# A change to a kernel

A Trainium2 kernel in Tile for eight cores. Each change is traced through the code before it is run; then its result is given, and at the end why.

## The inputs

From the reference program:

~~~python
D_MODEL = 2048
BATCH = 1
SEQ = 512
DEPTH = 2
SB_HEADS = 8
SB_HEAD_DIM = 128
SB_WIDTH = SB_HEADS * SB_HEAD_DIM
POOL_WINDOWS = (2, 4, 8, 16)
POOL_GROUPS = len(POOL_WINDOWS)
POOL_WIDTH = D_MODEL - SB_WIDTH
POOL_GROUP_DIM = POOL_WIDTH // POOL_GROUPS
MIX_WIDTH = SB_WIDTH + POOL_WIDTH
EVEN_IN = 4 * SB_WIDTH + 2 * POOL_WIDTH
BLOCK_Q = 128
RWKV_HEAD_DIM = 64
RWKV_HEADS = D_MODEL // RWKV_HEAD_DIM
DECAY_LORA = 96
ICLR_LORA = 96
GN_EPS = 64e-5
L2_EPS = 1e-12
LN_EPS = 1e-5
DEEPNORM_ALPHA = (2 * DEPTH) ** 0.25
DEEPNORM_BETA = (8 * DEPTH) ** -0.25
N_EVEN = (DEPTH + 1) // 2
N_ODD = DEPTH // 2
kernel_name = "hybrid_stickbreak_pool_rwkv7"
_drawn_inputs = setup_float32
def setup_float32(seed: int = 0) -> dict:
    key = jax.random.key(0)
    ks = list(jax.random.split(key, 32))
    f32 = jnp.float32
    def nrm(i, shape, scale):
        return scale * jax.random.normal(ks[i], shape, f32)
    def unif(i, shape, lo, hi):
        return jax.random.uniform(ks[i], shape, f32, lo, hi)
    D = D_MODEL
    H, N = RWKV_HEADS, RWKV_HEAD_DIM
    return {
        'x': nrm(0, (BATCH, SEQ, D), 1.0),
        'ev_w_in': nrm(1, (N_EVEN, D, EVEN_IN), D ** -0.5),
        'ev_w_pool': nrm(2, (N_EVEN, POOL_GROUPS, POOL_GROUP_DIM, POOL_GROUP_DIM), POOL_GROUP_DIM ** -0.5),
        'ev_pool_scale': 1.0 + nrm(3, (N_EVEN, POOL_WIDTH), 0.1),
        'ev_w_out': nrm(4, (N_EVEN, MIX_WIDTH, D), DEEPNORM_BETA * MIX_WIDTH ** -0.5),
        'od_mu': unif(5, (N_ODD, 6, D), 0.0, 1.0),
        'od_w_r': nrm(6, (N_ODD, D, D), D ** -0.5),
        'od_w_k': nrm(7, (N_ODD, D, D), D ** -0.5),
        'od_w_v': nrm(8, (N_ODD, D, D), D ** -0.5),
        'od_w_g': nrm(9, (N_ODD, D, D), D ** -0.5),
        'od_w0': unif(10, (N_ODD, D), -6.0, 1.0),
        'od_w1': nrm(11, (N_ODD, D, DECAY_LORA), D ** -0.5),
        'od_w2': nrm(12, (N_ODD, DECAY_LORA, D), 0.5 * DECAY_LORA ** -0.5),
        'od_a0': nrm(13, (N_ODD, D), 0.1),
        'od_a1': nrm(14, (N_ODD, D, ICLR_LORA), D ** -0.5),
        'od_a2': nrm(15, (N_ODD, ICLR_LORA, D), 0.5 * ICLR_LORA ** -0.5),
        'od_k_k': 0.85 + nrm(16, (N_ODD, D), 0.05),
        'od_k_a': 1.0 + nrm(17, (N_ODD, D), 0.05),
        'od_r_k': nrm(18, (N_ODD, H, N), 0.1),
        'od_gn_w': 1.0 + nrm(19, (N_ODD, D), 0.05),
        'od_gn_b': nrm(20, (N_ODD, D), 0.02),
        'od_w_o': nrm(21, (N_ODD, D, D), DEEPNORM_BETA * D ** -0.5),
        'ln_g': 1.0 + nrm(22, (DEPTH, D), 0.02),
        'ln_b': nrm(23, (DEPTH, D), 0.02),
    }
def setup_float32(seed=0):
    import zlib
    import numpy as np
    out = dict(_drawn_inputs(seed))
    spreads = {}
    factors = {'ev_pool_scale': 4.506,
     'od_w1': 8.0,
     'od_w2': 8.0,
     'od_a0': 8.0,
     'od_k_k': 38.881,
     'od_k_a': 6.398,
     'od_gn_w': 7.106,
     'od_gn_b': 26.939}
    for name, (base, spread) in spreads.items():
        noise = np.random.default_rng([zlib.crc32(name.encode()), seed]).standard_normal(out[name].shape)
        drawn = base * np.exp(spread * noise) if base else spread * noise
        out[name] = __import__('jax').numpy.asarray(drawn.astype(out[name].dtype))
    for name, factor in factors.items():
        out[name] = (out[name] * factor).astype(out[name].dtype)
    return out
def setup_inputs():
    return {k: jnp.asarray(v).astype(jnp.bfloat16) for k, v in setup_float32(0).items()}
~~~

## The kernel

This version passes the check below. Parts that the changes do not touch are left out, as marked.

~~~python
import math
from collections import deque
from contextlib import ExitStack
from concourse import mybir
import concourse.bass as bass
BF = mybir.dt.bfloat16
F32 = mybir.dt.float32
I32 = mybir.dt.int32
I16 = mybir.dt.int16
ACT = mybir.ActivationFunctionType
ALU = mybir.AluOpType
RG = [list(range(8))]
ALPHA = 4.0 ** 0.25
LN_EPS = 1e-5
GN_EPS = 64e-5
C0 = math.exp(-0.5) / 2.0
ds = bass.ds
CORES = ("core_a", "core_b", "hbm")
def input_shard_spec():
    spec = {
        "ev_w_pool": (None, ("core_a", "core_b"), None, "hbm"),
        "ev_pool_scale": (None, CORES),
# ... lines 23 to 36 left out
    return spec
def bc(ap, n):
    p, f = ap.shape
    return ap.unsqueeze(1).to_broadcast([p, n, f])
def kernel(tc, ins, outs):
    nc = tc.nc
    pid = nc.partition_id()
    V, S, G, T = nc.vector, nc.scalar, nc.gpsimd, nc.tensor
    with ExitStack() as es:
        cst = es.enter_context(tc.sbuf_pool(name="cst", bufs=1))
        ps = es.enter_context(tc.psum_pool(name="ps", bufs=1))
        def pt(dtype=F32, tag="ps", bufs=5):
            return ps.tile([128, 512] if dtype == F32 else [128, 1024], dtype, tag=tag, bufs=bufs, name="pst")
        def pj():
            return pt(F32, "pj", 3)
        def ag(o, i, stream):
            with tc.collective(replica_groups=RG, shared_outs=[o], sems=1, stream=stream) as cc:
                (r,) = cc.sems
                n = cc.remote_dma_broadcast_einops(o, i, remote_sem=r, repeat="R p f -> S p R f")
                cc.wait_inc(r, n, acquire=[o])
        def a2a(o, i, stream):
            with tc.collective(replica_groups=RG, shared_outs=[o], sems=1, stream=stream) as cc:
                (r,) = cc.sems
                n = cc.remote_dma_broadcast_einops(o, i, remote_sem=r, rearrange="R p S f -> S p R f")
                cc.wait_inc(r, n, acquire=[o])
        l0 = tc.sbuf_pool(name="l0", bufs=1)
        p0 = l0.__enter__()
        cnt = p0.tile([128, 16], F32, name="cnt")
        G.iota(cnt[:], pattern=[[1, 16]], base=1, channel_multiplier=0, allow_small_or_imprecise_dtypes=True)
        x = ins["x"][0]
        xr = cst.tile([128, 4, 2048], BF, tag="b0", name="xr")
        xview = x.rearrange("(a p) d -> p a d", p=128)
        win = ins["ev_w_in"][0].rearrange("(k p) n -> p k n", p=128)
        w4 = cst.tile([128, 4, 16, 128], BF, tag="b1", name="w4")
        wq, wk, wv, wga = [w4[:, i] for i in range(4)]
        wu = p0.tile([128, 16, 256], BF, name="wu")
        wgb = p0.tile([128, 16, 128], BF, name="wgb")
        grp = pid // 2
        def ldx(j):
            nc.sync.dma_start(out=xr[:, :, 512 * j:512 * j + 512], in_=xview[:, :, 512 * j:512 * j + 512])
        ldx(0)
        ldx(1)
        nc.sync.dma_start(out=wq, in_=win[:, :, ds(pid * 128, 128)])
        ldx(2)
        nc.sync.dma_start(out=wk, in_=win[:, :, ds(pid * 128 + 1024, 128)])
        ldx(3)
        nc.sync.dma_start(out=wv, in_=win[:, :, ds(pid * 128 + 2048, 128)])
        nc.sync.dma_start(out=wga, in_=win[:, :, ds(pid * 128 + 3072, 128)])
        nc.sync.dma_start(out=wu[:], in_=win[:, :, ds(grp * 256 + 4096, 256)])
        nc.sync.dma_start(out=wgb[:], in_=win[:, :, ds(pid * 128 + 5120, 128)])
        prow = cst.tile([32, 128], BF, name="prow")
        V.memset(prow[:], 0.0)
        rows = {}
        nrow = [0]
        def prm(name, src, n):
            rows[name] = nrow[0]
            nc.sync.dma_start(out=prow[nrow[0]:nrow[0] + n, :], in_=src)
            nrow[0] += n
        prm("mu", ins["od_mu"][0].rearrange("m (a f) -> (m a) f", a=2), 12)
        for nm in ["od_w0", "od_a0", "od_k_k", "od_k_a", "od_gn_w", "od_gn_b"]:
            prm(nm, ins[nm][:, :].rearrange("o (a f) -> (o a) f", a=2), 2)
        prm("od_r_k", ins["od_r_k"][0].flatten().rearrange("(a f) -> a f", a=2), 2)
        prm("g0", ins["ln_g"][0:1].rearrange("o (a f) -> (o a) f", a=2), 2)
        prm("b0", ins["ln_b"][0:1].rearrange("o (a f) -> (o a) f", a=2), 2)
        prm("ps", ins["ev_pool_scale"][0:1, :], 1)
        wpool = p0.tile([128, 2, 128], BF, name="wpool")
        nc.sync.dma_start(out=wpool[:], in_=ins["ev_w_pool"][0][0].rearrange("(i p) d -> p i d", p=128))
        gb = cst.tile([128, 2, 2, 256], BF, name="gb")
        for i, nm in enumerate(["ln_g", "ln_b"]):
            nc.sync.dma_start(out=gb[:, i, :, :], in_=ins[nm][:, :].unsqueeze(0).to_broadcast([128, 2, 256]))
        ident = cst.tile([128, 128], BF, name="ident")
        onesb = cst.tile([128, 128], BF, name="onesb")
        nones = cst.tile([128, 128], BF, name="nones")
        ntri = cst.tile([128, 128], BF, name="ntri")
# ... lines 111 to 114 left out
        xo = cst.tile([128, 4, 256], BF, name="xo")
        nc.sync.dma_start(out=xo[:], in_=xview[:, :, ds(pid * 256, 256)])
        wout = cst.tile([128, 16, 256], BF, tag="wo", name="wout")
        nc.sync.dma_start(out=wout[:], in_=ins["ev_w_out"][0].rearrange("(k p) n -> p k n", p=128))
        w1 = cst.tile([128, 2, 2, 96], BF, name="w1")
        nc.sync.dma_start(out=w1[:, 0, :, :], in_=ins["od_w1"][0].rearrange("(a p) n -> p a n", p=128))
        nc.sync.dma_start(out=w1[:, 1, :, :], in_=ins["od_a1"][0].rearrange("(a p) n -> p a n", p=128))
        w2 = cst.tile([96, 2, 256], BF, name="w2")
# ... lines 123 to 125 left out
        def ldw(eng, nm, tag=None):
            wl[nm] = cst.tile([128, 16, 256], BF, tag=tag or "t_" + nm, name="t_" + nm)
            eng.dma_start(out=wl[nm][:], in_=ins[nm][0].rearrange("(k p) n -> p k n", p=128))
        ldw(nc.sync, "od_w_k")
        tab = p0.tile([128, 8, 4], F32, name="tab")
# ... lines 131 to 135 left out
        gsel = p0.tile([128, 4], F32, name="gsel")
# ... lines 137 to 140 left out
        xT = cst.tile([128, 16, 512], BF, tag="b2", name="xT")
        def trx(kt):
            pq = pt(BF)
            for a in range(4):
                T.transpose(pq[:, 128 * a:128 * a + 128], xr[:, a, 128 * kt:128 * kt + 128], ident[:])
            if kt % 2 == 0:
                V.tensor_copy(xT[:, kt, :], pq[:, 0:512])
            else:
                S.copy(xT[:, kt, :], pq[:, 0:512])
        oq = pj()
        ok = pj()
        def qk(o, w, r):
            for kt in r:
                T.matmul(o[:], w[:, kt, :], xT[:, kt, :], start=(kt == 0), stop=(kt == 15))
# ... lines 155 to 164 left out
        qT = p0.tile([128, 512], BF, name="qT")
        S.activation(qT[:], oq[:], ACT.Copy, scale=128.0 ** -0.5)
        qk(ok, wk, range(12, 16))
        kT = p0.tile([128, 512], BF, name="kT")
        V.tensor_copy(kT[:], ok[:])
        def proj(w, c0=0):
            o = pj()
            for kt in range(16):
                T.matmul(o[:], w[:, kt, c0:c0 + 128], xT[:, kt, :], start=(kt == 0), stop=(kt == 15))
            return o
        vv = p0.tile([128, 4, 128], BF, name="vv")
        vt0 = p0.tile([128, 512], BF, name="vt0")
# ... lines 177 to 183 left out
        sp = p0.tile([128, 4, 512], BF, name="sp")
        for j in range(4):
# ... lines 186 to 190 left out
            d = sp[:, j, 128 * j:128 * j + 128]
            G.affine_select(out=d, in_=d, pattern=[[1, 128]], compare_op=ALU.is_gt, fill=0.0, base=0, channel_multiplier=-1)
        pooled = p0.tile([128, 2, 512], BF, name="pooled")
        def pool_group(i):
            uo = proj(wu, 128 * i)
            u = p0.tile([128, 512], F32, name="u")
            acc = p0.tile([128, 512], F32, name="accA")
            acc2 = p0.tile([128, 512], F32, name="accB")
            V.tensor_copy(u[:], uo[:])
            V.tensor_copy(acc[:, 0:1], u[:, 0:1])
            V.tensor_tensor(acc[:, 1:512], u[:, 1:512], u[:, 0:511], ALU.add)
            cur, nxt = acc, acc2
            for k in range(1, 4):
                sh = 2 ** k
                V.tensor_copy(nxt[:, 0:sh], cur[:, 0:sh])
                V.scalar_tensor_tensor(nxt[:, sh:512], cur[:, 0:512 - sh], gsel[:, k - 1:k], cur[:, sh:512], ALU.mult, ALU.add)
                cur, nxt = nxt, cur
            V.tensor_tensor(nxt[:, 0:16], cur[:, 0:16], cnt[:], ALU.mult)
            V.tensor_tensor(pooled[:, i, 0:16], nxt[:, 0:16], u[:, 0:16], ALU.subtract)
            V.scalar_tensor_tensor(pooled[:, i, 16:512], cur[:, 16:512], rw, u[:, 16:512], ALU.mult, ALU.subtract)
        mo = p0.tile([128, 2, 512], BF, name="mo")
        th = p0.tile([128, 512], F32, name="th")
        sg = p0.tile([128, 2, 512], F32, name="sg")
        ga = proj(wga)
        S.activation(th[:], ga[:], ACT.Tanh, scale=0.5)
        wt = p0.tile([128, 4, 512], BF, name="wt")
        for j in range(4):
            n = 512 - 128 * j
            z = zp[j]
            T.matmul(z[:, 0:n], ntri[:], sp[:, j, 128 * j:512], start=False, stop=(j == 3), skip_group_check=True)
            for j2 in range(j + 1, 4):
                T.matmul(z[:, 128 * (j2 - j):n], nones[:], sp[:, j2, 128 * j2:512], start=False, stop=(j2 == 3), skip_group_check=True)
            S.activation(wt[:, j, 128 * j:512], z[:, 0:n], ACT.Exp)
            d = wt[:, j, 128 * j:128 * j + 128]
            G.affine_select(out=d, in_=d, pattern=[[1, 128]], compare_op=ALU.is_gt, fill=0.0, base=0, channel_multiplier=-1)
        oa = pj()
        for j in range(4):
            T.matmul(oa[:, 128 * j:512], vv[:, j, :], wt[:, j, 128 * j:512], start=(j == 0), stop=(j == 3), skip_group_check=True)
        V.scalar_tensor_tensor(sg[:, 0, :], th[:], 1.0, ga[:], ALU.add, ALU.mult)
        V.scalar_tensor_tensor(mo[:, 0, :], oa[:], 0.5, sg[:, 0, :], ALU.mult, ALU.mult)
        mixT = [p0.tile([128, 8, 512], BF, name="mixT%d" % i) for i in range(2)]
        ag(mixT[0][:], mo[:, 0, :], "a")
        pool_group(0)
        pool_group(1)
        pp = pt(BF)
        T.transpose(pp[:, 0:32], prow[:], ident[0:32, 0:32])
        par = cst.tile([128, 32], F32, name="par")
        V.tensor_copy(par[:], pp[:, 0:32])
        def pc(name, j=0):
            r = rows[name] + j
            return par[:, r:r + 1]
        def mu(m, j):
            return pc("mu", 2 * m + j)
        der = cst.tile([128, 32], F32, name="der")
        nder = [0]
        def derive(name, n, *args):
            k = nder[0]
            nder[0] += n
            r = rows[name]
            V.tensor_scalar(der[:, k:k + n], par[:, r:r + n], *args)
            return [der[:, k + i:k + i + 1] for i in range(n)]
        (psh,) = derive("ps", 1, 0.5, None, ALU.mult)
        gbp = proj(wgb)
        mx = pj()
        for i in range(2):
            T.matmul(mx[:], wpool[:, i, :], pooled[:, i, :], start=(i == 0), stop=(i == 1))
        th2 = p0.tile([128, 512], F32, name="th2")
        S.activation(th2[:], gbp[:], ACT.Tanh, scale=0.5)
        V.scalar_tensor_tensor(sg[:, 1, :], th2[:], 1.0, gbp[:], ALU.add, ALU.mult)
        V.scalar_tensor_tensor(mo[:, 1, :], mx[:], psh, sg[:, 1, :], ALU.mult, ALU.mult)
        with tc.manual_schedule(engines={mybir.EngineType.Pool}):
            ag(mixT[1][:], mo[:, 1, :], "b")
            ldw(G, "od_w_v")
            ldw(G, "od_w_r")
            ldw(G, "od_w_g")
        w0h = derive("od_w0", 2, 0.5, None, ALU.mult)
        a0h = derive("od_a0", 2, 0.5, None, ALU.mult)
        kah = derive("od_k_a", 2, 0.5, None, ALU.mult)
        kac = derive("od_k_a", 2, -0.5, 1.0, ALU.mult, ALU.add)
        nkk = derive("od_k_k", 2, -0.5, None, ALU.mult)
        gwh = derive("od_gn_w", 2, 0.5, None, ALU.mult)
        gbh = derive("od_gn_b", 2, 0.5, None, ALU.mult)
        gneps = cst.tile([128, 1], F32, name="gneps")
        G.memset(gneps[:], GN_EPS)
        w1m = cst.tile([128, 2, 2, 96], BF, name="w1m")
        for i, m in enumerate([1, 4]):
            for j in range(2):
                V.tensor_scalar(w1m[:, i, j, :], w1[:, i, j, :], mu(m, j), None, ALU.mult)
        bones = cst.tile([128, 128], BF, name="bones")
        boneh = cst.tile([128, 128], BF, name="boneh")
        bonem = cst.tile([128, 128], BF, name="bonem")
        cmat = cst.tile([128, 128], BF, name="cmat")
        for t, v in ((bones, 1.0), (boneh, 0.5), (bonem, 1.0 / 64)):
            G.memset(t[:], 0.0)
            G.memset(t[0:64, 0:64], v)
            G.memset(t[64:128, 64:128], v)
        V.tensor_tensor(cmat[:], ident[:], bonem[:], ALU.subtract)
        ones32 = cst.tile([128, 128], F32, name="ones32")
        G.memset(ones32[:], 1.0)
        ip = cst.tile([128, 32], I32, name="ip")
        jf = cst.tile([128, 32], I32, name="jf")
# ... lines 292 to 294 left out
        gtl = cst.tile([128, 2, 32], F32, name="gtl")
        V.tensor_tensor(gtl[:, 0, :], ip[:], jf[:], ALU.is_gt)
        V.tensor_tensor(gtl[:, 1, :], jf[:], ip[:], ALU.is_gt)
        V.tensor_tensor(ip[:], ip[:], jf[:], ALU.bitwise_xor)
        yy = cst.tile([128, 2, 32], F32, name="yy")
        for i in range(2):
            V.tensor_tensor(yy[:, i, :], ip[:], gtl[:, i, :], ALU.mult)
        Ip = cst.tile([128, 32], BF, name="Ip")
        V.tensor_scalar(Ip[:], ip[:], 0, None, ALU.is_equal)
        mstr = cst.tile([128, 32], I16, name="mstr")
        V.tensor_scalar(mstr[:], yy[:, 1, :], 1.0, None, ALU.is_ge)
        ge = cst.tile([128, 6, 32], F32, name="ge")
        lvlL = cst.tile([128, 5, 32], I16, name="lvlL")
# ... lines 308 to 310 left out
        lvU0 = cst.tile([128, 32], I16, name="lvU0")
        V.tensor_scalar(ge[:, 0, :], yy[:, 1, :], 2.0, None, ALU.is_ge)
        V.tensor_tensor(lvU0[:], mstr[:], ge[:, 0, :], ALU.subtract)
        NTb = [cst.tile([128, 8, 128], BF, name="NTb%d" % j) for j in range(2)]
        mstrb = cst.tile([128, 32], BF, name="mstrb")
        V.tensor_copy(mstrb[:], mstr[:])
        NTp = [cst.tile([128, 8, 32], BF, name="NTp%d" % j) for j in range(2)]
        Tp = [cst.tile([128, 8, 32], BF, name="Tp%d" % j) for j in range(2)]
        TTp = [cst.tile([128, 8, 32], BF, name="TTp%d" % j) for j in range(2)]
        T11 = [cst.tile([64, 8, 64], BF, name="T11%d" % j) for j in range(2)]
        TT = [cst.tile([128, 8, 128], BF, name="TT%d" % j) for j in range(2)]
# ... lines 322 to 326 left out
        def out_proj_ln(pool, nm, phases, w, resid, stream):
            yp = [pt() for _ in range(4)]
            nph = len(phases)
            for ph, kts in enumerate(phases):
                last = ph == nph - 1
                def mm(a, i, f, k):
                    T.matmul(yp[a][:, 0:256], f(a), w[:, k, :], start=(ph == 0 and i == 0), stop=(last and i == len(kts) - 1))
                if last:
                    for a in range(4):
                        for i, (f, k) in enumerate(kts):
                            mm(a, i, f, k)
                else:
                    for i, (f, k) in enumerate(kts):
                        for a in range(4):
                            mm(a, i, f, k)
            s = pool.tile([128, 4, 256], F32, tag="lp", name=nm + "s")
            st = pool.tile([128, 8], F32, name=nm + "st")
            junk = pool.tile([128, 256], F32, name=nm + "junk")
            for a in range(4):
                V.scalar_tensor_tensor(s[:, a, :], resid[:, a, :], ALPHA, yp[a][:, 0:256], ALU.mult, ALU.add, accum_out=st[:, a:a + 1])
                S.activation(junk[:], s[:, a, :], ACT.Square, accum_out=st[:, 4 + a:5 + a])
            sta = pool.tile([128, 8, 8], F32, name=nm + "sta")
            ag(sta[:], st[:], stream)
            tot = pool.tile([128, 8], F32, name=nm + "tot")
            V.tensor_reduce(tot[:], sta[:].rearrange("p r f -> p f r"), mybir.AxisListType.X, ALU.add)
            V.tensor_scalar(tot[:], tot[:], 1.0 / 2048, None, ALU.mult)
            m2 = pool.tile([128, 4], F32, name=nm + "m2")
            V.tensor_tensor(m2[:], tot[:, 0:4], tot[:, 0:4], ALU.mult)
            V.scalar_tensor_tensor(m2[:], tot[:, 4:8], LN_EPS, m2[:], ALU.add, ALU.subtract)
            rs = pool.tile([128, 4], F32, name=nm + "rs")
            S.activation(rs[:], m2[:], ACT.Abs_reciprocal_sqrt)
            return s, tot, rs
        phases = [[((lambda a, r=r, i=i: mixT[i][:, r, 128 * a:128 * a + 128]), 8 * i + r) for r in range(8)] for i in range(2)]
        s0, tot0, rs0 = out_proj_ln(p0, "y0", phases, wout, xo, "c")
        xn = cst.tile([128, 4, 256], BF, name="xn")
        pq2 = [pt(BF) for _ in range(2)]
        for a in range(4):
            V.tensor_scalar(xn[:, a, :], s0[:, a, :], tot0[:, a:a + 1], rs0[:, a:a + 1], ALU.subtract, ALU.mult)
            for j in range(2):
                T.transpose(pq2[j][:, 128 * a:128 * a + 128], xn[:, a, 128 * j:128 * j + 128], ident[:])
        xc = cst.tile([128, 2, 512], BF, name="xc")
        xx = cst.tile([128, 2, 512], BF, name="xx")
        for j in range(2):
            S.activation(xc[:, j, :], pq2[j][:, 0:512], ACT.Identity, scale=pc("g0", j), bias=pc("b0", j))
            V.tensor_tensor(xx[:, j, 1:512], xc[:, j, 0:511], xc[:, j, 1:512], ALU.subtract)
            V.tensor_scalar(xx[:, j, 0:1], xc[:, j, 0:1], -1.0, None, ALU.mult)
        l0.__exit__(None, None, None)
        p1 = es.enter_context(tc.sbuf_pool(name="l1", bufs=1))
        lp = p1.tile([128, 8, 2, 64], F32, tag="lp", name="lp")
        V.memset(lp[96:128, :, :, :], 0.0)
        for i in range(2):
            h = pt()
            for j in range(2):
                T.matmul(h[0:96, :], w1[:, i, j, :], xc[:, j, :], start=(j == 0), stop=False)
                T.matmul(h[0:96, :], w1m[:, i, j, :], xx[:, j, :], start=False, stop=(j == 1))
            S.copy(lp[0:96, :, i, :], h[0:96, :].rearrange("p (s t) -> p s t", s=8))
        lr = cst.tile([128, 8, 128], F32, tag="lr", name="lr")
        gath = {}
        mks = {}
        def mix(nm, m):
            mk = p1.tile([128, 2, 512], BF, tag="mk", bufs=4, name="mk_" + nm)
            for j in range(2):
                V.tensor_scalar(mk[:, j, :], xx[:, j, :], mu(m, j), None, ALU.mult)
                V.tensor_tensor(mk[:, j, :], mk[:, j, :], xc[:, j, :], ALU.add)
            mks[nm] = mk
        def ag2(o, i, stream):
            with tc.collective(replica_groups=RG, shared_outs=[o], sems=2, stream=stream) as cc:
                n = [cc.remote_dma_broadcast_einops(o[:, j], i[:, j, :], remote_sem=cc.sems[j], repeat="R p f -> S p R f") for j in range(2)]
                for j in range(2):
                    cc.wait_inc(cc.sems[j], n[j], acquire=[o[:, j]])
        def mix_ag(nm, stream, tag):
            gath[nm] = cst.tile([128, 2, 8, 512], BF, tag=tag, name="g_" + nm)
            ag2(gath[nm][:], mks[nm][:], stream)
        ls = p1.tile([128, 128], F32, name="ls")
        lh = p1.tile([128, 128], BF, name="lh")
        lha = cst.tile([128, 8, 128], BF, name="lha")
        with tc.manual_schedule(engines={mybir.EngineType.Pool}):
            mix("k", 2)
            gath["k"] = cst.tile([128, 2, 8, 512], BF, tag="b0", name="g_k")
            ag(gath["k"][:, 0], mks["k"][:, 0, :], "e0")
            a2a(lr[:], lp[:].rearrange("p s i t -> p s (i t)"), "d")
            ag(gath["k"][:, 1], mks["k"][:, 1, :], "e1")
            V.tensor_reduce(ls[:], lr[:].rearrange("p r f -> p f r"), mybir.AxisListType.X, ALU.add)
            S.activation(lh[:, 0:64], ls[:, 0:64], ACT.Tanh)
            V.tensor_copy(lh[:, 64:128], ls[:, 64:128])
            mix("v", 3)
            mix("r", 0)
            mix("g", 5)
            ag(lha[:], lh[:], "d")
            mix_ag("v", "f", "b1")
            mix_ag("r", "g", "b2")
            ldw(G, "od_w_o", "wo")
            mix_ag("g", "h", "b0")
        x1r = cst.tile([128, 4, 256], F32, name="x1r")
        def lora(i, j):
            h = pt()
            T.matmul(h[:], w2[:, i, 128 * j:128 * j + 128], lha[0:96, :, 64 * i:64 * i + 64], start=True, stop=True)
            return h
        def f2(nm, dt=F32, tag=None):
            return p1.tile([128, 2, 512], dt, tag=tag or nm, name=nm)
        def c4(ap):
            return ap.rearrange("p (c t) -> p c t", c=4)
        cs = p1.tile([128, 2, 4, 129], F32, name="cs")
        ep = p1.tile([128, 2, 4, 129], F32, name="ep")
        em = f2("em")
        tha = f2("tha")
        KQ, BT, K2, RT = [f2(n, BF) for n in ("KQ", "BT", "K2", "RT")]
        V.memset(cs[:, :, :, 0:1], 0.0)
        tham, kme = f2("tham"), f2("kme")
        dg = p1.tile([128, 2, 3, 128], BF, name="dg")
        for j in range(2):
            hw = lora(0, j)
            tw = p1.tile([128, 512], F32, tag="rn%d" % j, name="tw")
            S.activation(tw[:], hw[:], ACT.Tanh, scale=0.5, bias=w0h[j])
            ha = lora(1, j)
            S.activation(tha[:, j, :], ha[:], ACT.Tanh, scale=0.5, bias=a0h[j])
            for c in range(4):
                V.tensor_tensor_scan(cs[:, j, c, 1:129], ones32[:], tw[:, 128 * c:128 * c + 128], 0.0, ALU.add, ALU.add)
            S.activation(ep[:, j, :, :], cs[:, j, :, :], ACT.Exp, scale=-C0)
            S.activation(c4(em[:, j, :]), cs[:, j, :, 1:129], ACT.Exp, scale=C0)
            V.scalar_tensor_tensor(tham[:, j, :], tha[:, j, :], 1.0, em[:, j, :], ALU.add, ALU.mult)
            km = p1.tile([128, 512], F32, tag="un%d" % j, name="km")
            S.activation(km[:], tha[:, j, :], ACT.Identity, scale=kah[j], bias=kac[j])
            V.tensor_tensor(kme[:, j, :], km[:], em[:, j, :], ALU.mult)
        for j in range(2):
            for c in range(3):
                G.tensor_scalar(dg[:, j, c, :], ident[:], ep[:, j, c, 128:129], 1.0, ALU.mult, ALU.mult)
        V.tensor_tensor(x1r[:], xn[:], bc(gb[:, 0, 0, :], 4), ALU.mult)
        V.tensor_tensor(x1r[:], x1r[:], bc(gb[:, 1, 0, :], 4), ALU.add)
        def projT(nm, j, o, r):
            w = wl["od_w_" + nm]
            g = gath[nm]
            for i in r:
                T.matmul(o[:], w[:, 2 * (i % 8) + i // 8, 128 * j:128 * j + 128], g[:, i // 8, i % 8, :], start=(i == 0), stop=(i == 15))
        kp = [pj(), pj()]
        kq2 = [p1.tile([128, 512], BF, name="kq2%d" % j) for j in range(2)]
        rn = [p1.tile([128, 512], F32, name="rn%d" % j) for j in range(2)]
        un = [p1.tile([128, 512], F32, name="un%d" % j) for j in range(2)]
        def sumsq(j):
            ss = pt()
            T.matmul(ss[:], bones[:], kq2[j][:], start=True, stop=True)
            S.activation(rn[j][:], ss[:], ACT.Abs_reciprocal_sqrt)
        def kprep(j):
            V.scalar_tensor_tensor(un[j][:], rn[j][:], 1e12, kp[j][:], ALU.min, ALU.mult)
            V.scalar_tensor_tensor(BT[:, j, :], un[j][:], nkk[j], tham[:, j, :], ALU.mult, ALU.mult)
            V.scalar_tensor_tensor(c4(KQ[:, j, :]), c4(un[j][:]), pc("od_k_k", j), ep[:, j, :, 0:128], ALU.mult, ALU.mult)
        projT("k", 0, kp[0], range(8))
        projT("k", 1, kp[1], range(8))
        projT("k", 0, kp[0], range(8, 16))
        S.activation(kq2[0][:], kp[0][:], ACT.Square, scale=pc("od_k_k", 0))
        V.tensor_tensor(K2[:, 0, :], kp[0][:], kme[:, 0, :], ALU.mult)
        sumsq(0)
        kprep(0)
        projT("k", 1, kp[1], range(8, 16))
        S.activation(kq2[1][:], kp[1][:], ACT.Square, scale=pc("od_k_k", 1))
        V.tensor_tensor(K2[:, 1, :], kp[1][:], kme[:, 1, :], ALU.mult)
        Vt = p1.tile([128, 4, 256], BF, name="Vt")
        Z = cst.tile([128, 4, 4, 128], BF, tag="lr", name="Z")
        WY = p1.tile([128, 4, 4, 128], BF, tag="lp", name="WY")
        BPt = p1.tile([128, 3, 256], BF, name="BPt")
        KPt = p1.tile([128, 3, 256], BF, name="KPt")
        vT = f2("vT", BF)
        AkT = p1.tile([128, 4, 4, 128], BF, tag="em", name="AkT")
        RbT = p1.tile([128, 4, 4, 128], BF, tag="tha", name="RbT")
        RkT = p1.tile([128, 4, 4, 129], BF, tag="cs", name="RkT")
        def vproj(j):
            o = pj()
            for i in range(4):
                projT("v", j, o, range(4 * i, 4 * i + 4))
                if i == 3:
                    S.copy(vT[:, j, :], o[:])
                yield
        def vtrans(j):
            pq = pt(BF)
            for c in range(4):
                T.transpose(pq[:, 128 * c:128 * c + 128], vT[:, j, 128 * c:128 * c + 128], ident[:])
            V.tensor_copy(Vt[:, :, 128 * j:128 * j + 128], pq[:, 0:512].rearrange("p (c d) -> p c d", c=4))
            yield
        def kqtrans(j):
            pq = pt(BF)
            for c in range(4):
                T.transpose(pq[:, 128 * c:128 * c + 128], KQ[:, j, 128 * c:128 * c + 128], ident[:])
            S.copy(Z[:, 2 * j:2 * j + 2, :, 0:64], pq[:, 0:512].rearrange("p (c q d) -> p q c d", c=4, q=2))
            yield
        def decayed(j):
            for src, dst in ((BT, BPt), (K2, KPt)):
                o = pt()
                for c in range(3):
                    T.matmul(o[:, 128 * c:128 * c + 128], src[:, j, 128 * c:128 * c + 128], dg[:, j, c, :], start=True, stop=True)
                S.copy(dst[:, :, 128 * j:128 * j + 128], o[:, 0:384].rearrange("p (c d) -> p c d", c=3))
                yield
        def score(dst, L, Rr, j, op):
            for q in range(2):
                o = pt()
                for c in range(4):
                    sl = slice(128 * c, 128 * c + 128)
                    T.matmul(o[:, sl], L[64 * q:64 * q + 64, j, sl], Rr[64 * q:64 * q + 64, j, sl], start=True, stop=True)
                d = dst[:, 2 * j + q, :, 0:128]
                S.copy(d, c4(o[:]))
                G.affine_select(out=d, in_=d, pattern=[[0, 4], [1, 128]], compare_op=op, fill=0.0, base=0, channel_multiplier=-1)
                yield
        def akv(j):
            o = pt()
            for q in range(2):
                for c in range(4):
                    T.matmul(o[:, 256 * q + 64 * c:256 * q + 64 * c + 64], AkT[:, 2 * j + q, c, :], Vt[:, c, 64 * (2 * j + q):64 * (2 * j + q) + 64], start=True, stop=True)
            S.copy(Z[:, 2 * j:2 * j + 2, :, 64:128], o[:].rearrange("p (q c d) -> p q c d", q=2, c=4))
            yield
        def rproj(j):
            o = pj()
            for i in range(4):
                projT("r", j, o, range(4 * i, 4 * i + 4))
                if i == 3:
                    V.tensor_tensor(c4(RT[:, j, :]), c4(o[:]), ep[:, j, :, 1:129], ALU.mult)
                yield
        sgl = f2("sgl", F32, "tham")
        def gproj(j):
            o = pj()
            for i in range(4):
                projT("g", j, o, range(4 * i, 4 * i + 4))
                if i == 3:
                    tg = p1.tile([128, 512], F32, tag="rn%d" % j, name="tg")
                    S.activation(tg[:], o[:], ACT.Tanh, scale=0.5)
                    V.scalar_tensor_tensor(sgl[:, j, :], tg[:], 1.0, o[:], ALU.add, ALU.mult)
                yield
        gB = f2("gB", F32, "kme")
        def bonus(j):
            rk = p1.tile([128, 512], BF, name="rk")
            V.scalar_tensor_tensor(rk[:], RT[:, j, :], pc("od_r_k", j), K2[:, j, :], ALU.mult, ALU.mult)
            o = pt()
            T.matmul(o[:], boneh[:], rk[:], start=True, stop=True)
            V.tensor_tensor(gB[:, j, :], o[:], vT[:, j, :], ALU.mult)
            yield
        def inverse(j):
            NT, Nb, Tj, TTj, Tf, t11 = NTp[j], NTb[j], Tp[j], TTp[j], TT[j], T11[j]
            NTf = p1.tile([128, 8, 128], BF, name="NTf%d" % j)
            X1 = p1.tile([128, 8, 32], BF, name="X1%d" % j)
            X6 = p1.tile([128, 8, 64], BF, name="X6%d" % j)
            sl4 = [slice(32 * b, 32 * b + 32) for b in range(4)]
            def p32(t):
                return t[:, 0:256].rearrange("p (u d) -> p u d", u=8)
            def diag():
                for s in sl4[0:2]:
                    V.tensor_copy(Tf[s, :, s], TTj[s, :, :])
                for s in sl4[2:4]:
                    S.copy(Tf[s, :, s], TTj[s, :, :])
# ... lines 573 to 624 left out
            V.tensor_copy(t11[32:64, :, 0:32], ov[32:64, :, :])
            S.copy(Tf[0:32, :, 32:64], ov[0:32, :, :])
            V.tensor_copy(Tf[64:96, :, 96:128], ov[64:96, :, :])
            yield
            o = pt()
            o6v = o[:].rearrange("p (u d) -> p u d", u=8)
            for u in range(8):
                T.matmul(o6v[64:128, u, :], NTf[0:64, u, 64:128], t11[:, u, :], start=True, stop=True)
            S.copy(X6[64:128, 0:4, :], o6v[64:128, 0:4, :])
            V.tensor_copy(X6[64:128, 4:8, :], o6v[64:128, 4:8, :])
            yield
            o = pt()
            o6v = o[:].rearrange("p (u d) -> p u d", u=8)
            for u in range(8):
                T.matmul(o6v[0:64, u, :], X6[64:128, u, :], Tf[64:128, u, 64:128], start=True, stop=True)
            S.copy(Tf[0:64, 0:4, 64:128], o6v[0:64, 0:4, :])
            V.tensor_copy(Tf[0:64, 4:8, 64:128], o6v[0:64, 4:8, :])
            yield
        Mt = p1.tile([128, 2, 2, 64], BF, name="Mt")
        Sst = p1.tile([128, 2, 4, 64], BF, name="Sst")
        QT = p1.tile([128, 2, 4, 128], BF, name="QT")
        oT = f2("oT", BF, "K2")
        mo1 = f2("mo1", BF, "RT")
        oO, oN = [None, None], [None, None]
        def hsl(h):
            return slice(64 * h, 64 * h + 64)
        def tz(j):
            for q in range(2):
                o = pt()
                for c in range(4):
                    T.matmul(o[:, 128 * c:128 * c + 128], TT[j][:, 4 * q + c, :], Z[:, 2 * j + q, c, :], start=True, stop=True)
                if q == 0:
                    S.copy(WY[:, :, 2 * j + q, :], c4(o[:]))
                else:
                    V.tensor_copy(WY[:, :, 2 * j + q, :], c4(o[:]))
                yield
        def trans(j):
            o = pt()
            for c in (1, 2):
                for q in range(2):
                    h = 2 * j + q
                    oo = o[64 * q:64 * q + 64, 64 * c:64 * c + 64]
                    T.matmul(oo, WY[:, c, h, 0:64], BPt[:, c, hsl(h)], start=True, stop=False)
                    T.matmul(oo, ident[64 * q:64 * q + 64, 64 * q:64 * q + 64], dg[64 * q:64 * q + 64, j, c, 64 * q:64 * q + 64], start=False, stop=True)
            V.tensor_copy(Mt[:, j, :, :], o[:, 64:192].rearrange("p (c d) -> p c d", c=2))
            o = pt()
            oN[j] = o
            for c in range(3):
                for q in range(2):
                    h = 2 * j + q
                    oo = o[64 * q:64 * q + 64, 64 * c:64 * c + 64]
                    T.matmul(oo, KPt[:, c, hsl(h)], Vt[:, c, hsl(h)], start=(c == 0), stop=False, skip_group_check=True)
                    T.matmul(oo, BPt[:, c, hsl(h)], WY[:, c, h, 64:128], start=False, stop=(c == 0), skip_group_check=True)
            V.tensor_copy(Sst[:, j, 1, :], o[:, 0:64])
            yield
        def qtm(j):
            o = pt()
            for c in range(1, 4):
                for q in range(2):
                    h = 2 * j + q
                    T.matmul(o[64 * q:64 * q + 64, 128 * c:128 * c + 128], WY[:, c, h, 0:64], RbT[:, h, c, :], start=True, stop=True)
            V.tensor_tensor(QT[:, j, 1:4, :], o[:, 128:512].rearrange("p (c t) -> p c t", c=3), RT[:, j, 128:512].rearrange("p (c t) -> p c t", c=3), ALU.add)
            yield
        def chain(j, c):
            o = oN[j]
            for q in range(2):
                s = slice(64 * q, 64 * q + 64)
                T.matmul(o[s, 64 * c:64 * c + 64], Mt[s, j, c - 1, :], Sst[s, j, c, :], start=False, stop=True, skip_group_check=True)
            V.tensor_copy(Sst[:, j, c + 1, :], o[:, 64 * c:64 * c + 64])
            yield
        def omain(j):
            o = pj()
            oO[j] = o
            for c in range(4):
                sl = slice(128 * c, 128 * c + 128)
                for q in range(2):
                    h = 2 * j + q
                    oo = o[64 * q:64 * q + 64, sl]
                    T.matmul(oo, Vt[:, c, hsl(h)], RkT[:, h, c, 0:128], start=(c == 0), stop=False, skip_group_check=True)
                for q in range(2):
                    h = 2 * j + q
                    oo = o[64 * q:64 * q + 64, sl]
                    T.matmul(oo, WY[:, c, h, 64:128], RbT[:, h, c, :], start=False, stop=(c == 0), skip_group_check=True)
                if c % 2:
                    yield
        def ostate(j):
            o = oO[j]
            for c in range(1, 4):
                for q in range(2):
                    s = slice(64 * q, 64 * q + 64)
                    T.matmul(o[s, 128 * c:128 * c + 128], Sst[s, j, c, :], QT[s, j, c, :], start=False, stop=True, skip_group_check=True)
            yield
        fill = deque()
        def run(*gens):
            for g in gens:
                for _ in g:
                    pass
        def pump(n):
            while n > 0 and fill:
                try:
                    next(fill[0])
                    n -= 1
                except StopIteration:
                    fill.popleft()
        sumsq(1)
        i0, i1 = inverse(0), inverse(1)
        next(i0)
        kprep(1)
        next(i0)
        next(i1)
        next(i1)
        fill.extend([kqtrans(0), kqtrans(1), score(AkT, K2, KQ, 0, ALU.is_gt), score(AkT, K2, KQ, 1, ALU.is_gt)])
        fill.extend([vproj(0), vproj(1), vtrans(0), vtrans(1), akv(0), akv(1), decayed(0), decayed(1)])
        fill.extend([rproj(0), rproj(1)])
        for j in range(2):
            fill.extend([score(RbT, BT, RT, j, ALU.is_ge), score(RkT, K2, RT, j, ALU.is_ge), bonus(j)])
        live = [i0, i1]
        while live:
            for g in list(live):
                try:
                    next(g)
                    pump(2)
                except StopIteration:
                    live.remove(g)
        pump(1000)
        fill.extend([gproj(0), gproj(1)])
        run(tz(0), tz(1))
        pump(2)
        run(trans(0), qtm(0), trans(1), qtm(1))
        for c in (1, 2):
            run(chain(0, c), chain(1, c))
            pump(2)
            run(omain(c - 1))
            pump(1)
        pump(1000)
        ogt = cst.tile([128, 2, 8, 512], BF, tag="b1", name="ogt")
        og = [ogt[:, j] for j in range(2)]
        ocp = [None, None]
        for j in range(2):
            run(ostate(j))
            S.copy(oT[:, j, :], oO[j][:])
            V.scalar_tensor_tensor(gB[:, j, :], gB[:, j, :], gbh[j], sgl[:, j, :], ALU.add, ALU.mult)
        for j in range(2):
            oc = pj()
            T.matmul(oc[:], cmat[:], oT[:, j, :], start=True, stop=True)
            o2 = p1.tile([128, 512], BF, tag="o2", bufs=2, name="o2")
            S.activation(o2[:], oc[:], ACT.Square)
            av = p1.tile([128, 512], F32, tag="un%d" % j, name="av")
            V.scalar_tensor_tensor(av[:], oc[:], gwh[j], sgl[:, j, :], ALU.mult, ALU.mult)
            vr = pj()
            T.matmul(vr[:], bonem[:], o2[:], start=True, stop=True)
            rr = p1.tile([128, 512], F32, tag="rn%d" % j, name="rr")
            S.activation(rr[:], vr[:], ACT.Abs_reciprocal_sqrt, bias=gneps[:, 0:1])
            V.tensor_tensor(av[:], av[:], rr[:], ALU.mult)
            V.tensor_tensor(mo1[:, j, :], av[:], gB[:, j, :], ALU.add)
        ag2(ogt[:], mo1[:], "i")
        phases = [[((lambda a, r=r, j=j: og[j][:, r, 128 * a:128 * a + 128]), 2 * r + j) for r in range(8)] for j in range(2)]
        s1, tot1, rs1 = out_proj_ln(p1, "y1", phases, wl["od_w_o"], x1r, "c")
        fo = p1.tile([128, 4, 256], BF, tag="KQ", name="fo")
        fa = cst.tile([128, 8, 1024], BF, tag="b2", name="fa")
        for a in range(4):
            V.tensor_scalar(s1[:, a, :], s1[:, a, :], tot1[:, a:a + 1], rs1[:, a:a + 1], ALU.subtract, ALU.mult)
            V.tensor_tensor(s1[:, a, :], s1[:, a, :], gb[:, 0, 1, :], ALU.mult)
            V.tensor_tensor(fo[:, a, :], s1[:, a, :], gb[:, 1, 1, :], ALU.add)
        ag(fa[:], fo[:].rearrange("p a f -> p (a f)"), "k")
        fav = fa[:].rearrange("p r (a f) -> p r a f", a=4)
        for a in range(4):
            nc.sync.dma_start(out=outs[0][0][128 * a:128 * a + 128, :].rearrange("(p) (r f) -> p r f", r=8), in_=fav[:, :, a, :])
~~~

## The check

Each version is built for the chip and then run in the instruction-level simulator with its race detector on. The run must end, and the outputs must be finite and agree with the reference within bounds. A version can fail by a data race, a semaphore race, a deadlock, NaN or inf, wrong values, a read of memory that it has not written, or a refusal by the build. The simulator fills memory that was never written with NaN and refuses most reads of bytes that still belong to an earlier tile. Tile gives a tile its slot at its first write; tiles of one tag take their slots in the order in which the code first writes them, while other ready work may be reordered; a deadlock over slots is found when the kernel is built.

## Change 1, to the kernel above

~~~diff
--- before.py
+++ after.py
@@ -81,8 +81,8 @@
         nc.sync.dma_start(out=wk, in_=win[:, :, ds(pid * 128 + 1024, 128)])
         ldx(3)
         nc.sync.dma_start(out=wv, in_=win[:, :, ds(pid * 128 + 2048, 128)])
+        nc.sync.dma_start(out=wu[:], in_=win[:, :, ds(grp * 256 + 4096, 256)])
         nc.sync.dma_start(out=wga, in_=win[:, :, ds(pid * 128 + 3072, 128)])
-        nc.sync.dma_start(out=wu[:], in_=win[:, :, ds(grp * 256 + 4096, 256)])
         nc.sync.dma_start(out=wgb[:], in_=win[:, :, ds(pid * 128 + 5120, 128)])
         prow = cst.tile([32, 128], BF, name="prow")
         V.memset(prow[:], 0.0)
@@ -208,11 +208,7 @@
             V.tensor_tensor(nxt[:, 0:16], cur[:, 0:16], cnt[:], ALU.mult)
             V.tensor_tensor(pooled[:, i, 0:16], nxt[:, 0:16], u[:, 0:16], ALU.subtract)
             V.scalar_tensor_tensor(pooled[:, i, 16:512], cur[:, 16:512], rw, u[:, 16:512], ALU.mult, ALU.subtract)
-        mo = p0.tile([128, 2, 512], BF, name="mo")
-        th = p0.tile([128, 512], F32, name="th")
-        sg = p0.tile([128, 2, 512], F32, name="sg")
-        ga = proj(wga)
-        S.activation(th[:], ga[:], ACT.Tanh, scale=0.5)
+        pool_group(0)
         wt = p0.tile([128, 4, 512], BF, name="wt")
         for j in range(4):
             n = 512 - 128 * j
@@ -223,6 +219,12 @@
             S.activation(wt[:, j, 128 * j:512], z[:, 0:n], ACT.Exp)
             d = wt[:, j, 128 * j:128 * j + 128]
             G.affine_select(out=d, in_=d, pattern=[[1, 128]], compare_op=ALU.is_gt, fill=0.0, base=0, channel_multiplier=-1)
+        pool_group(1)
+        mo = p0.tile([128, 2, 512], BF, name="mo")
+        th = p0.tile([128, 512], F32, name="th")
+        sg = p0.tile([128, 2, 512], F32, name="sg")
+        ga = proj(wga)
+        S.activation(th[:], ga[:], ACT.Tanh, scale=0.5)
         oa = pj()
         for j in range(4):
             T.matmul(oa[:, 128 * j:512], vv[:, j, :], wt[:, j, 128 * j:512], start=(j == 0), stop=(j == 3), skip_group_check=True)
@@ -230,8 +232,6 @@
         V.scalar_tensor_tensor(mo[:, 0, :], oa[:], 0.5, sg[:, 0, :], ALU.mult, ALU.mult)
         mixT = [p0.tile([128, 8, 512], BF, name="mixT%d" % i) for i in range(2)]
         ag(mixT[0][:], mo[:, 0, :], "a")
-        pool_group(0)
-        pool_group(1)
         pp = pt(BF)
         T.transpose(pp[:, 0:32], prow[:], ident[0:32, 0:32])
         par = cst.tile([128, 32], F32, name="par")
@@ -273,9 +273,11 @@
         gneps = cst.tile([128, 1], F32, name="gneps")
         G.memset(gneps[:], GN_EPS)
         w1m = cst.tile([128, 2, 2, 96], BF, name="w1m")
+        w1s = cst.tile([128, 2, 2, 96], BF, name="w1s")
         for i, m in enumerate([1, 4]):
             for j in range(2):
                 V.tensor_scalar(w1m[:, i, j, :], w1[:, i, j, :], mu(m, j), None, ALU.mult)
+                V.tensor_tensor(w1s[:, i, j, :], w1[:, i, j, :], w1m[:, i, j, :], ALU.subtract)
         bones = cst.tile([128, 128], BF, name="bones")
         boneh = cst.tile([128, 128], BF, name="boneh")
         bonem = cst.tile([128, 128], BF, name="bonem")
@@ -377,8 +379,8 @@
         for i in range(2):
             h = pt()
             for j in range(2):
-                T.matmul(h[0:96, :], w1[:, i, j, :], xc[:, j, :], start=(j == 0), stop=False)
-                T.matmul(h[0:96, :], w1m[:, i, j, :], xx[:, j, :], start=False, stop=(j == 1))
+                T.matmul(h[0:96, :], w1s[:, i, j, :], xc[:, j, :], start=(j == 0), stop=False, skip_group_check=True)
+                T.matmul(h[0:96, 1:512], w1m[:, i, j, :], xc[:, j, 0:511], start=False, stop=(j == 1), skip_group_check=True)
             S.copy(lp[0:96, :, i, :], h[0:96, :].rearrange("p (s t) -> p s t", s=8))
         lr = cst.tile([128, 8, 128], F32, tag="lr", name="lr")
         gath = {}
@@ -401,10 +403,10 @@
         lh = p1.tile([128, 128], BF, name="lh")
         lha = cst.tile([128, 8, 128], BF, name="lha")
         with tc.manual_schedule(engines={mybir.EngineType.Pool}):
+            a2a(lr[:], lp[:].rearrange("p s i t -> p s (i t)"), "d")
             mix("k", 2)
             gath["k"] = cst.tile([128, 2, 8, 512], BF, tag="b0", name="g_k")
             ag(gath["k"][:, 0], mks["k"][:, 0, :], "e0")
-            a2a(lr[:], lp[:].rearrange("p s i t -> p s (i t)"), "d")
             ag(gath["k"][:, 1], mks["k"][:, 1, :], "e1")
             V.tensor_reduce(ls[:], lr[:].rearrange("p r f -> p f r"), mybir.AxisListType.X, ALU.add)
             S.activation(lh[:, 0:64], ls[:, 0:64], ACT.Tanh)
@@ -446,20 +448,18 @@
             S.activation(c4(em[:, j, :]), cs[:, j, :, 1:129], ACT.Exp, scale=C0)
             V.scalar_tensor_tensor(tham[:, j, :], tha[:, j, :], 1.0, em[:, j, :], ALU.add, ALU.mult)
             km = p1.tile([128, 512], F32, tag="un%d" % j, name="km")
-            S.activation(km[:], tha[:, j, :], ACT.Identity, scale=kah[j], bias=kac[j])
+            V.tensor_scalar(km[:], tha[:, j, :], kah[j], kac[j], ALU.mult, ALU.add)
             V.tensor_tensor(kme[:, j, :], km[:], em[:, j, :], ALU.mult)
         for j in range(2):
             for c in range(3):
                 G.tensor_scalar(dg[:, j, c, :], ident[:], ep[:, j, c, 128:129], 1.0, ALU.mult, ALU.mult)
-        V.tensor_tensor(x1r[:], xn[:], bc(gb[:, 0, 0, :], 4), ALU.mult)
-        V.tensor_tensor(x1r[:], x1r[:], bc(gb[:, 1, 0, :], 4), ALU.add)
         def projT(nm, j, o, r):
             w = wl["od_w_" + nm]
             g = gath[nm]
             for i in r:
                 T.matmul(o[:], w[:, 2 * (i % 8) + i // 8, 128 * j:128 * j + 128], g[:, i // 8, i % 8, :], start=(i == 0), stop=(i == 15))
         kp = [pj(), pj()]
-        kq2 = [p1.tile([128, 512], BF, name="kq2%d" % j) for j in range(2)]
+        kq2 = [p1.tile([128, 512], BF, tag="kq2%d" % j, name="kq2%d" % j) for j in range(2)]
         rn = [p1.tile([128, 512], F32, name="rn%d" % j) for j in range(2)]
         un = [p1.tile([128, 512], F32, name="un%d" % j) for j in range(2)]
         def sumsq(j):
@@ -469,7 +469,7 @@
         def kprep(j):
             V.scalar_tensor_tensor(un[j][:], rn[j][:], 1e12, kp[j][:], ALU.min, ALU.mult)
             V.scalar_tensor_tensor(BT[:, j, :], un[j][:], nkk[j], tham[:, j, :], ALU.mult, ALU.mult)
-            V.scalar_tensor_tensor(c4(KQ[:, j, :]), c4(un[j][:]), pc("od_k_k", j), ep[:, j, :, 0:128], ALU.mult, ALU.mult)
+            return V.scalar_tensor_tensor(c4(KQ[:, j, :]), c4(un[j][:]), pc("od_k_k", j), ep[:, j, :, 0:128], ALU.mult, ALU.mult)
         projT("k", 0, kp[0], range(8))
         projT("k", 1, kp[1], range(8))
         projT("k", 0, kp[0], range(8, 16))
@@ -643,8 +643,8 @@
         Mt = p1.tile([128, 2, 2, 64], BF, name="Mt")
         Sst = p1.tile([128, 2, 4, 64], BF, name="Sst")
         QT = p1.tile([128, 2, 4, 128], BF, name="QT")
-        oT = f2("oT", BF, "K2")
-        mo1 = f2("mo1", BF, "RT")
+        oT = [p1.tile([128, 512], BF, tag="kq2%d" % j, name="oT%d" % j) for j in range(2)]
+        mo1 = p1.tile([128, 2, 512], BF, tag="mk", bufs=4, name="mo1")
         oO, oN = [None, None], [None, None]
         def hsl(h):
             return slice(64 * h, 64 * h + 64)
@@ -714,59 +714,12 @@
                     s = slice(64 * q, 64 * q + 64)
                     T.matmul(o[s, 128 * c:128 * c + 128], Sst[s, j, c, :], QT[s, j, c, :], start=False, stop=True, skip_group_check=True)
             yield
-        fill = deque()
-        def run(*gens):
-            for g in gens:
-                for _ in g:
-                    pass
-        def pump(n):
-            while n > 0 and fill:
-                try:
-                    next(fill[0])
-                    n -= 1
-                except StopIteration:
-                    fill.popleft()
-        sumsq(1)
-        i0, i1 = inverse(0), inverse(1)
-        next(i0)
-        kprep(1)
-        next(i0)
-        next(i1)
-        next(i1)
-        fill.extend([kqtrans(0), kqtrans(1), score(AkT, K2, KQ, 0, ALU.is_gt), score(AkT, K2, KQ, 1, ALU.is_gt)])
-        fill.extend([vproj(0), vproj(1), vtrans(0), vtrans(1), akv(0), akv(1), decayed(0), decayed(1)])
-        fill.extend([rproj(0), rproj(1)])
-        for j in range(2):
-            fill.extend([score(RbT, BT, RT, j, ALU.is_ge), score(RkT, K2, RT, j, ALU.is_ge), bonus(j)])
-        live = [i0, i1]
-        while live:
-            for g in list(live):
-                try:
-                    next(g)
-                    pump(2)
-                except StopIteration:
-                    live.remove(g)
-        pump(1000)
-        fill.extend([gproj(0), gproj(1)])
-        run(tz(0), tz(1))
-        pump(2)
-        run(trans(0), qtm(0), trans(1), qtm(1))
-        for c in (1, 2):
-            run(chain(0, c), chain(1, c))
-            pump(2)
-            run(omain(c - 1))
-            pump(1)
-        pump(1000)
-        ogt = cst.tile([128, 2, 8, 512], BF, tag="b1", name="ogt")
-        og = [ogt[:, j] for j in range(2)]
-        ocp = [None, None]
-        for j in range(2):
-            run(ostate(j))
-            S.copy(oT[:, j, :], oO[j][:])
+        og = [cst.tile([128, 8, 512], BF, tag="t_od_w_" + "kv"[j], name="og%d" % j) for j in range(2)]
+        def gn(j):
             V.scalar_tensor_tensor(gB[:, j, :], gB[:, j, :], gbh[j], sgl[:, j, :], ALU.add, ALU.mult)
-        for j in range(2):
+            S.copy(oT[j][:], oO[j][:])
             oc = pj()
-            T.matmul(oc[:], cmat[:], oT[:, j, :], start=True, stop=True)
+            T.matmul(oc[:], cmat[:], oT[j][:], start=True, stop=True)
             o2 = p1.tile([128, 512], BF, tag="o2", bufs=2, name="o2")
             S.activation(o2[:], oc[:], ACT.Square)
             av = p1.tile([128, 512], F32, tag="un%d" % j, name="av")
@@ -777,7 +730,30 @@
             S.activation(rr[:], vr[:], ACT.Abs_reciprocal_sqrt, bias=gneps[:, 0:1])
             V.tensor_tensor(av[:], av[:], rr[:], ALU.mult)
             V.tensor_tensor(mo1[:, j, :], av[:], gB[:, j, :], ALU.add)
-        ag2(ogt[:], mo1[:], "i")
+            ag(og[j][:], mo1[:, j, :], "i%d" % j)
+        def run(*gens):
+            for g in gens:
+                for _ in g:
+                    pass
+        def inter(*gens):
+            live = list(gens)
+            while live:
+                for g in list(live):
+                    try:
+                        next(g)
+                    except StopIteration:
+                        live.remove(g)
+        sumsq(1)
+        last = kprep(1)
+        with tc.issue_after(last.ins):
+            V.tensor_tensor(x1r[:], xn[:], bc(gb[:, 0, 0, :], 4), ALU.mult)
+            V.tensor_tensor(x1r[:], x1r[:], bc(gb[:, 1, 0, :], 4), ALU.add)
+        inter(inverse(0), inverse(1))
+        for j in range(2):
+            run(kqtrans(j), score(AkT, K2, KQ, j, ALU.is_gt), vproj(j), vtrans(j), akv(j), decayed(j), rproj(j),
+                score(RbT, BT, RT, j, ALU.is_ge), score(RkT, K2, RT, j, ALU.is_ge), bonus(j), tz(j), trans(j))
+            run(gproj(j), chain(j, 1), qtm(j), omain(j), chain(j, 2), ostate(j))
+            gn(j)
         phases = [[((lambda a, r=r, j=j: og[j][:, r, 128 * a:128 * a + 128]), 2 * r + j) for r in range(8)] for j in range(2)]
         s1, tot1, rs1 = out_proj_ln(p1, "y1", phases, wl["od_w_o"], x1r, "c")
         fo = p1.tile([128, 4, 256], BF, tag="KQ", name="fo")
~~~

### Trace

1. Hunks in order.
- `wu` is loaded before `wga`, both on the sync queue.
- `pool_group(0)` moves before the `z` loop and `pool_group(1)` after it. `mo`, `th`, `sg` and `ga` follow. This alters the order of "pj" banks and reuses `u`, `accA`, `accB`.
- New `w1s` in `cst`, [128,2,2,96] BF, 768 B.
- The `h` matmuls use `w1s` on `xc`, and `w1m` on `xc[:, j, 0:511]` into columns 1 to 511.
- `a2a` moves ahead of stream "e0" in the Pool-ordered block.
- `km` moves from ScalarE to VectorE.
- `x1r` is written after `kprep(1)`, under `issue_after`.
- `oT` becomes two tiles on tags `kq20` and `kq21`; `mo1` goes to tag "mk"; `ogt` becomes `og[0]`, `og[1]` on `t_od_w_k`, `t_od_w_v`.
- The pumped schedule becomes `inter` over the inverses and then a loop per `j`; `ag2` "i" becomes two `ag` calls on "i0" and "i1".

2. Early layer. Does `pool_group(0)` read anything not yet written? `wu` has its DMA above and `cnt` its iota. `gsel` and `rw` are set in lines left out, but no printed line between the old and the new call sites defines them, so the move skips no definition. On "pj" (3 banks) the sequence is now uo0, uo1, ga, oa, gbp, mx. `uo` is dropped after `V.tensor_copy(u[:], uo[:])`. `ga` and `oa` are live together, two of three. The `zp` tiles stay open in other banks, and a start flag clears only its own bank's bits. Closed.

3. Token-shift algebra. The old sum was w1·xc[t] + w1m·(xc[t-1] − xc[t]), which equals (w1 − w1m)·xc[t] + w1m·xc[t-1]. At t = 0 the old `xx` was −xc[0], leaving (w1 − w1m)·xc[0]. The new second matmul skips column 0 and gives the same. `w1s` rounds once to bf16, a size of error that `xx` and `w1m` already had.

4. PSUM bits for `h`. At j=0 the 512-column matmul has start and sets all bits. Columns 1:512 then add. At j=1 columns 0:512 add and 1:512 add with stop. Does column 0 miss its stop? The Trainium skill's PSUM page states that `last_mm` has no observable effect, and both calls carry `skip_group_check=True`. The output starts 4 bytes into the bank, aligned for fp32, and ends at byte 2048. The `S.copy` reads 96 written partitions.

5. `w1s` itself: the subtraction reads `w1` and the `w1m` slice written on the line before it. Tile orders this pair on VectorE. All four (i, j) slices are filled before use.

6. Space. Growth is 768 B in `cst`, and the total is near the limit, so it is added up. Printed `cst` tiles before the change: tags b0, b1, b2 49,152; four `t_` weights 32,768; `wo` 8,192; the remaining printed tiles 41,568; total 131,680. Printed `p1`: mk 8,192; lp, em, tha, tham, kme 20,480; cs and ep 8,256; KQ, BT, K2, RT 8,192; kq2, rn, un 10,240; the rest 24,704; total 80,064. The sum is 211,744, and with `w1s` 212,512, against about 212,800. That leaves about 300 B. `og` (2 × 8,192) sits in existing weight slots, `oT` and `mo1` in existing slots of equal size. `inverse` is partly left out, as are some constant lines; a tile allocated there would shrink the margin by an unknown amount. The printed tiles fit.

7. `a2a` first. Could Pool order make a cycle between cores? The exchange needs `lp`, which depends on `xc`, `w1s` and `w1m`, none of them products of "e0". Every core issues the exchange first, so no peer waits on a later collective. `lr` is its tag's first tile; `Z` is written later, after the reduction into `ls`. Closed.

8. `km`: `tensor_scalar` with two fp32 [128,1] scalars, `kah[j]` and `kac[j]`, mult then add; legal on VectorE and the same formula. `x1r` reads `xn` and `gb`, both kept in `cst`, and is first read in the second `out_proj_ln`. The edge from `last` points backward in code on one engine, and neither `kprep(1)` nor anything it needs waits for the `x1r` writes, so no cycle arises.

9. Tag turnover. `oT[0]` replaces `kq2[0]`, whose reader is `sumsq(0)`; `oT[1]` replaces `kq2[1]`, read by `sumsq(1)`, emitted before any `gn`. "mk" holds k, v, r, g in four slots; `mo1` is fifth and needs only an earlier gather's source freed, and none of those gathers depends on `mo1`. `og[0]` needs `od_w_k` free: its reads end with `projT("k", 1, kp[1], range(8, 16))`. `og[1]` needs `od_w_v` free: `vproj(1)` precedes `gn(1)`. Had `og[0]` taken the v slot, `vproj(1)` would still lie ahead; `"kv"[0]` is k, which closes this.

10. Can a peer overwrite `od_w_k` while this core still reads it? `ag` declares `shared_outs=[o]`, and Tile's collectives carry ready signals that peers wait for. The wait acquires `o` before readers. Streams "i0" and "i1" have a semaphore each.

11. Loop for j=0. `kqtrans`, `score`, `vproj`, `vtrans`, `akv` fill both halves of `Z[:, 0:2]` before `tz(0)`. `trans(0)` writes `Sst[:,0,1]` and leaves `oN[0]` open. `chain(0,1)` adds into columns 64:128 and writes `Sst[:,0,2]`; `qtm` fills QT 1 to 3; `omain` opens `oO[0]`; `chain(0,2)` writes `Sst[:,0,3]`; `ostate` reads states 1 to 3. All are written first. j=1 repeats this on its own slices.

12. Banks in that loop. `oN[j]` is one "ps" bank held over a single further `pt()` in `qtm`, of five. "pj" runs vproj, rproj, gproj, oO, oc, vr; `oO` is freed by `S.copy(oT[j][:], oO[j][:])` before `vr` is needed. The start at c == 0 covers q=0 on partitions 0–63 and q=1 on 64–127, different quadrants, so neither clears the other. Later columns find clear bits and overwrite, then add.

13. Slot changes now met mid-loop: `sgl` on "tham" is first written in `gproj(0)`, after both `kprep` calls; `gB` on "kme" in `bonus(0)`, after both K2 products; `rr` after `tg` on `rn0`. `inter` alternates the two inverses after `kprep(1)`, so their `BT` and `KQ` exist. The final phases index `og[j][:, r, ...]` with weight `2 * r + j`, unchanged.

14. Forecast. No step yields an unordered access, a cycle or an unwritten read. The riskiest new access is the remote write into `og[0]` on the old key-weight slot, closed by the tag `"kv"[j]` and the collective's `shared_outs`. The remaining doubt is the printed margin of about 300 B. A pass is expected.

Verdict before the run: it passes the check (chance of passing: 82 in 100).

### Result

The version passed the check.

## Why change 1 passed

A near version deadlocked:

~~~text
concourse.bass_interp.DeadlockException: Deadlock detected!
Tile ogt_932 (needed by I-1564, InstRemoteDMABroadcastHostgenTriggerAnt from kernel.py::53) is waiting for a slot of tag 'b1' of pool 'cst' (bufs=1); all of that tag's slots are held by g_v_786.
Tile fa_1888 (needed by I-1902, InstRemoteDMABroadcastHostgenTriggerAnt from kernel.py::53) is waiting for a slot of tag 'b2' of pool 'cst' (bufs=1); all of that tag's slots are held by g_r_794.
Tile oT_930 (needed by I-1550, InstTensorCopy from kernel.py::721) is waiting for a slot of tag 'K2' of pool 'l1' (bufs=1); all of that tag's slots are held by K2_820.
[cut]
~~~

From that version to this one:

~~~diff
--- before.py
+++ after.py
@@ -460,5 +460,5 @@
                 T.matmul(o[:], w[:, 2 * (i % 8) + i // 8, 128 * j:128 * j + 128], g[:, i // 8, i % 8, :], start=(i == 0), stop=(i == 15))
         kp = [pj(), pj()]
-        kq2 = [p1.tile([128, 512], BF, name="kq2%d" % j) for j in range(2)]
+        kq2 = [p1.tile([128, 512], BF, tag="kq2%d" % j, name="kq2%d" % j) for j in range(2)]
         rn = [p1.tile([128, 512], F32, name="rn%d" % j) for j in range(2)]
         un = [p1.tile([128, 512], F32, name="un%d" % j) for j in range(2)]
@@ -644,6 +644,6 @@
         Sst = p1.tile([128, 2, 4, 64], BF, name="Sst")
         QT = p1.tile([128, 2, 4, 128], BF, name="QT")
-        oT = f2("oT", BF, "K2")
-        mo1 = f2("mo1", BF, "RT")
+        oT = [p1.tile([128, 512], BF, tag="kq2%d" % j, name="oT%d" % j) for j in range(2)]
+        mo1 = p1.tile([128, 2, 512], BF, tag="mk", bufs=4, name="mo1")
         oO, oN = [None, None], [None, None]
         def hsl(h):
@@ -715,11 +715,10 @@
                     T.matmul(o[s, 128 * c:128 * c + 128], Sst[s, j, c, :], QT[s, j, c, :], start=False, stop=True, skip_group_check=True)
             yield
-        ogt = cst.tile([128, 2, 8, 512], BF, tag="b1", name="ogt")
-        og = [ogt[:, j] for j in range(2)]
+        og = [cst.tile([128, 8, 512], BF, tag="t_od_w_" + "kv"[j], name="og%d" % j) for j in range(2)]
         def gn(j):
             V.scalar_tensor_tensor(gB[:, j, :], gB[:, j, :], gbh[j], sgl[:, j, :], ALU.add, ALU.mult)
-            S.copy(oT[:, j, :], oO[j][:])
+            S.copy(oT[j][:], oO[j][:])
             oc = pj()
-            T.matmul(oc[:], cmat[:], oT[:, j, :], start=True, stop=True)
+            T.matmul(oc[:], cmat[:], oT[j][:], start=True, stop=True)
             o2 = p1.tile([128, 512], BF, tag="o2", bufs=2, name="o2")
             S.activation(o2[:], oc[:], ACT.Square)
@@ -732,5 +731,5 @@
             V.tensor_tensor(av[:], av[:], rr[:], ALU.mult)
             V.tensor_tensor(mo1[:, j, :], av[:], gB[:, j, :], ALU.add)
-            ag(og[j], mo1[:, j, :], "i%d" % j)
+            ag(og[j][:], mo1[:, j, :], "i%d" % j)
         def run(*gens):
             for g in gens:
~~~

The change runs all of j=0 through `gn(0)` before the j=1 work. A tile first written in `gn(0)` whose slot's old tile still has a reader in j=1 waits for that reader, and if the reader in turn stands behind that tile, the wait never ends. That is where it could have broken.

The near version put `oT` on `K2`, `mo1` on `RT` and `ogt` on `b1`. K2 is still read by `decayed(1)`, `score(RkT, K2, RT, j, ALU.is_ge)` and `bonus(1)`, and `g_v` by `vproj(1)`, all written later. The printed part of its message names three waits: `oT_930` held up by `K2_820`, `ogt_932` by `g_v_786`, and `fa_1888`, the final gather, by `g_r_794`. The likely closing link: `oc` needs `oT`, and tiles of tag "pj" are first written in code order, so the projections of j=1 stand behind `oc` and the K2 readers that need them cannot run. The printed part of the message does not show that link, and no printed line shows `ogt` or `mo1` closing a cycle without `oT`.

Here `tag="kq2%d" % j` gives `oT` a slot last read in `sumsq(j)`, `mo1` takes an "mk" slot, and `og[0]` takes `od_w_k`, whose last read is `projT("k", 1, kp[1], range(8, 16))`. `og[1]` takes `od_w_v`, after `vproj(1)`.

The rule, from the check's statement of Tile and the message: a slot is given at first write, and in a tag with bufs=1 the next tile waits while the old tile still holds the slot.

On a chip. No chip run of this version is shown, and a pass in the simulator leaves that open.

The trace in hindsight. The forecast was right. Step 9 decided it: it traced `oT`, `mo1`, `og[0]` and `og[1]` to tags whose earlier readers end first, and saw that `og[0]` on the v slot would have left `vproj(1)` ahead. It did not ask what the old tags `K2`, `RT` and `b1` would have done, which are the tags of the near version.

The sums of step 6 recount to 131,680, 80,064 and 212,512 B, leaving about 300 B.

Step 6 left open the hidden lines of `inverse` and the constants; the build settles that the version fits. Step 2 left the definitions of `gsel` and `rw` to hidden lines; the pass settles that too for this simulator.

To carry over. When a loop over halves is changed so that the first half finishes before the second starts, check for every tile first written in the first half's tail that its slot's old tile has no reader in the second half that stands behind that tile.
